# Final RMSNorm moved to token-major form: PSUM transposes, row sums on ScalarE, broadcast final gain, output scaling split over ScalarE and VectorE

A Trainium2 kernel in raw Bass, reviewed for correctness before it was run.

## The reference

~~~python
import jax, jax.numpy as jnp
from jax import lax
import numpy as np
D_MODEL = 1024
BATCH = 1
SEQ = 128
DEPTH = 2
DEC_BATCH = 1
DEC_SEQ = 128
PAST_LEN = 128
GRID_W = 64
N_EVEN = (DEPTH + 1) // 2
N_ODD = DEPTH // 2
POOL_WINDOWS = (2, 4, 8, 16)
POOL_GROUPS = 4
POOL_GROUP_DIM = D_MODEL // 8
POOL_DIM = POOL_GROUPS * POOL_GROUP_DIM
HEAD_DIM = 64
N_Q_HEADS = (D_MODEL // 2) // HEAD_DIM
N_KV_HEADS = 2
Q_PER_KV = N_Q_HEADS // N_KV_HEADS
Q_DIM = N_Q_HEADS * HEAD_DIM
KV_DIM = N_KV_HEADS * HEAD_DIM
ATTN_WINDOW = 128
ATTN_BLOCK = 128
ATTN_SCALE = HEAD_DIM ** -0.5
ROPE_BASE = 10000.0
ROPE_AXIS_DIM = HEAD_DIM // 2
IN_AB = POOL_DIM + Q_DIM + 2 * KV_DIM
MIX_AB = POOL_DIM + Q_DIM
CONV_DIM = D_MODEL
CONV_WIDTH = 31
N_GROUPS = 4
EXPERTS_PER_GROUP = 4
N_EXPERTS = N_GROUPS * EXPERTS_PER_GROUP
TOP_K_IN_GROUP = 2
EXPERT_HIDDEN = D_MODEL // 2
EPS = 1e-6
NEG_BIG = -1e30
kernel_name = "hybrid_pool_swa_conformer_hmoe_dit_step"
def rmsnorm(x, g):
    xf = x.astype(jnp.float32)
    y = xf * lax.rsqrt(jnp.mean(xf * xf, axis=-1, keepdims=True) + EPS)
    return (y * g.astype(jnp.float32)).astype(x.dtype)
def layernorm(x, g, b):
    xf = x.astype(jnp.float32)
    mu = jnp.mean(xf, axis=-1, keepdims=True)
    var = jnp.mean(jnp.square(xf - mu), axis=-1, keepdims=True)
    y = (xf - mu) * lax.rsqrt(var + EPS) * g.astype(jnp.float32) + b.astype(jnp.float32)
    return y.astype(x.dtype)
def modulation(cond, w_ada, b_ada):
    m = jax.nn.silu(cond) @ w_ada + b_ada
    return jnp.split(m[:, None, :], 6, axis=-1)
def centred_mean(u, window):
    n = u.shape[1]
    lo = window // 2
    hi = window - lo - 1
    uf = u.astype(jnp.float32)
    cs = jnp.concatenate([jnp.zeros_like(uf[:, :1]), jnp.cumsum(uf, axis=1)], axis=1)
    t = jnp.arange(n)
    start = jnp.clip(t - lo, 0, n)
    end = jnp.clip(t + hi + 1, 0, n)
    total = cs[:, end] - cs[:, start]
    count = (end - start).astype(jnp.float32)[None, :, None]
    return (total / count).astype(u.dtype)
def pool_mixer(u, w_pool, pool_scale):
    b, n, _ = u.shape
    ug = u.reshape(b, n, POOL_GROUPS, POOL_GROUP_DIM)
    pooled = jnp.stack([centred_mean(ug[:, :, g], w) - ug[:, :, g]
                        for g, w in enumerate(POOL_WINDOWS)], axis=2)
    mixed = jnp.einsum('bngc,gcd->bngd', pooled, w_pool)
    return mixed.reshape(b, n, POOL_DIM) * pool_scale
def axial_rope_tables(n):
    rows = n // GRID_W
    t = jnp.arange(rows * GRID_W)
    row = (t // GRID_W).astype(jnp.float32)
    col = (t % GRID_W).astype(jnp.float32)
    inv = ROPE_BASE ** (-jnp.arange(0, ROPE_AXIS_DIM, 2, dtype=jnp.float32) / ROPE_AXIS_DIM)
    def table(p):
        ang = p[:, None] * inv[None, :]
        ang = jnp.concatenate([ang, ang], axis=-1)
        return jnp.cos(ang)[None, :, None, :], jnp.sin(ang)[None, :, None, :]
    return table(row), table(col)
def rotate(x, cos, sin):
    half = x.shape[-1] // 2
    rot = jnp.concatenate([-x[..., half:], x[..., :half]], axis=-1)
    return x * cos + rot * sin
def apply_axial_rope(x, tables):
    (cr, sr), (cc, sc) = tables
    xf = x.astype(jnp.float32)
    xr = rotate(xf[..., :ROPE_AXIS_DIM], cr, sr)
    xc = rotate(xf[..., ROPE_AXIS_DIM:], cc, sc)
    return jnp.concatenate([xr, xc], axis=-1).astype(x.dtype)
def split_ab(proj):
    b, n, _ = proj.shape
    a = proj[..., :POOL_DIM]
    q = proj[..., POOL_DIM:POOL_DIM + Q_DIM].reshape(b, n, N_Q_HEADS, HEAD_DIM)
    k = proj[..., POOL_DIM + Q_DIM:POOL_DIM + Q_DIM + KV_DIM].reshape(b, n, N_KV_HEADS, HEAD_DIM)
    v = proj[..., POOL_DIM + Q_DIM + KV_DIM:].reshape(b, n, N_KV_HEADS, HEAD_DIM)
    return a, q, k, v
def sink_logits(sink, shape):
    s = sink.astype(jnp.float32).reshape((1,) * (len(shape) - 4) + (N_KV_HEADS, Q_PER_KV, 1, 1))
    return jnp.broadcast_to(s, shape[:-1] + (1,))
def context_attention(q, k, v, sink):
    b, l = q.shape[0], q.shape[1]
    qg = q.reshape(b, l, N_KV_HEADS, Q_PER_KV, HEAD_DIM)
    s = jnp.einsum('bqhgd,bkhd->bhgqk', qg, k).astype(jnp.float32) * ATTN_SCALE
    p = jax.nn.softmax(jnp.concatenate([s, sink_logits(sink, s.shape)], axis=-1), axis=-1)[..., :-1]
    o = jnp.einsum('bhgqk,bkhd->bqhgd', p.astype(v.dtype), v)
    return o.reshape(b, l, Q_DIM)
def latent_window_attention(q, k, v, ck, cv, sink):
    b, n = q.shape[0], q.shape[1]
    nb = n // ATTN_BLOCK
    lc = ck.shape[1]
    qb = q.reshape(b, nb, ATTN_BLOCK, N_KV_HEADS, Q_PER_KV, HEAD_DIM)
    def band(x):
        xp = jnp.pad(x, ((0, 0), (ATTN_BLOCK, ATTN_BLOCK), (0, 0), (0, 0)))
        xp = xp.reshape(b, nb + 2, ATTN_BLOCK, N_KV_HEADS, HEAD_DIM)
        return jnp.concatenate([xp[:, :-2], xp[:, 1:-1], xp[:, 2:]], axis=2)
    kw, vw = band(k), band(v)
    blk = jnp.arange(nb)[:, None]
    qpos = blk * ATTN_BLOCK + jnp.arange(ATTN_BLOCK)[None, :]
    kpos = (blk - 1) * ATTN_BLOCK + jnp.arange(3 * ATTN_BLOCK)[None, :]
    valid = ((jnp.abs(qpos[:, :, None] - kpos[:, None, :]) <= ATTN_WINDOW)
             & (kpos[:, None, :] >= 0) & (kpos[:, None, :] < n))
    s_loc = jnp.einsum('bnqhgd,bnkhd->bnhgqk', qb, kw).astype(jnp.float32) * ATTN_SCALE
    s_loc = jnp.where(valid[None, :, None, None], s_loc, NEG_BIG)
    s_ctx = jnp.einsum('bnqhgd,bkhd->bnhgqk', qb, ck).astype(jnp.float32) * ATTN_SCALE
    p = jax.nn.softmax(jnp.concatenate([s_loc, s_ctx, sink_logits(sink, s_loc.shape)], axis=-1), axis=-1)
    wl = 3 * ATTN_BLOCK
    p_loc = p[..., :wl].astype(v.dtype)
    p_ctx = p[..., wl:wl + lc].astype(v.dtype)
    o = (jnp.einsum('bnhgqk,bnkhd->bnqhgd', p_loc, vw)
         + jnp.einsum('bnhgqk,bkhd->bnqhgd', p_ctx, cv))
    return o.reshape(b, n, Q_DIM)
def even_mixer_context(h, w_in, w_pool, pool_scale, sink, w_out):
    a, q, k, v = split_ab(h @ w_in)
    y = jnp.concatenate([pool_mixer(a, w_pool, pool_scale), context_attention(q, k, v, sink)], axis=-1)
    return y @ w_out, k, v
def even_mixer_latent(h, ck, cv, w_in, w_pool, pool_scale, sink, w_out):
    a, q, k, v = split_ab(h @ w_in)
    tables = axial_rope_tables(h.shape[1])
    q = apply_axial_rope(q, tables)
    k = apply_axial_rope(k, tables)
    y = jnp.concatenate([pool_mixer(a, w_pool, pool_scale),
                         latent_window_attention(q, k, v, ck, cv, sink)], axis=-1)
    return y @ w_out
def conformer_conv(h, w1, b1, w_dw, b_dw, ln_g, ln_b, w2, b2):
    u = h @ w1 + b1
    u = u[..., :CONV_DIM] * jax.nn.sigmoid(u[..., CONV_DIM:])
    u = lax.conv_general_dilated(u, w_dw[:, None, :], window_strides=(1,),
                                 padding=[(CONV_WIDTH // 2, CONV_WIDTH // 2)],
                                 dimension_numbers=('NWC', 'WIO', 'NWC'),
                                 feature_group_count=CONV_DIM) + b_dw
    u = jax.nn.silu(layernorm(u, ln_g, ln_b))
    return u @ w2 + b2
def hierarchical_moe(h, w_grp, w_exp, w1, w3, w2):
    b, n, d = h.shape
    t = h.reshape(b * n, d)
    g_prob = jax.nn.softmax((t @ w_grp).astype(jnp.float32), axis=-1)
    g_idx = jnp.argmax(g_prob, axis=-1)
    g_w = jnp.take_along_axis(g_prob, g_idx[:, None], axis=-1)
    e_logits = jnp.einsum('td,gde->tge', t, w_exp).astype(jnp.float32)
    e_logits = jnp.take_along_axis(e_logits, g_idx[:, None, None], axis=1)[:, 0]
    top_v, top_i = lax.top_k(e_logits, TOP_K_IN_GROUP)
    e_w = jax.nn.softmax(top_v, axis=-1) * g_w
    expert = g_idx[:, None] * EXPERTS_PER_GROUP + top_i
    gate = jnp.sum(jax.nn.one_hot(expert, N_EXPERTS, dtype=jnp.float32) * e_w[..., None], axis=1)
    hg = jnp.einsum('td,edf->tef', t, w1)
    hu = jnp.einsum('td,edf->tef', t, w3)
    a = jax.nn.silu(hg) * hu * gate[..., None].astype(t.dtype)
    y = jnp.einsum('tef,efd->td', a, w2)
    return y.reshape(b, n, d)
def setup_inputs(seed: int = 0) -> dict:
    key = jax.random.key(seed)
    ks = iter(jax.random.split(key, 40))
    def nrm(shape, scale):
        return jax.random.normal(next(ks), shape, jnp.float32) * scale
    D = D_MODEL
    return {
        "x_prompt": nrm((BATCH, SEQ, D), 1.0),
        "x_sample": nrm((DEC_BATCH, DEC_SEQ, D), 1.0),
        "cache_k": nrm((DEC_BATCH, N_EVEN, PAST_LEN, N_KV_HEADS, HEAD_DIM), 1.0),
        "cache_v": nrm((DEC_BATCH, N_EVEN, PAST_LEN, N_KV_HEADS, HEAD_DIM), 1.0),
        "c": nrm((DEC_BATCH, D), 1.0),
        "c_ctx": nrm((D,), 1.0),
        "w_ada": nrm((DEPTH, D, 6 * D), 0.5 * D ** -0.5),
        "b_ada": nrm((DEPTH, 6 * D), 0.02),
        "norm_mix_g": 1.0 + nrm((DEPTH, D), 0.05),
        "norm_ffn_g": 1.0 + nrm((DEPTH, D), 0.05),
        "w_in_ab": nrm((N_EVEN, D, IN_AB), D ** -0.5),
        "pool_w": nrm((N_EVEN, POOL_GROUPS, POOL_GROUP_DIM, POOL_GROUP_DIM), POOL_GROUP_DIM ** -0.5),
        "pool_scale": 1.0 + nrm((N_EVEN, POOL_DIM), 0.1),
        "attn_sink": nrm((N_EVEN, N_Q_HEADS), 0.5),
        "w_out_ab": nrm((N_EVEN, MIX_AB, D), MIX_AB ** -0.5),
        "conv_w1": nrm((N_ODD, D, 2 * CONV_DIM), D ** -0.5),
        "conv_b1": nrm((N_ODD, 2 * CONV_DIM), 0.02),
        "conv_dw": nrm((N_ODD, CONV_WIDTH, CONV_DIM), CONV_WIDTH ** -0.5),
        "conv_dw_b": nrm((N_ODD, CONV_DIM), 0.02),
        "conv_ln_g": 1.0 + nrm((N_ODD, CONV_DIM), 0.05),
        "conv_ln_b": nrm((N_ODD, CONV_DIM), 0.02),
        "conv_w2": nrm((N_ODD, CONV_DIM, D), CONV_DIM ** -0.5),
        "conv_b2": nrm((N_ODD, D), 0.02),
        "router_grp": nrm((DEPTH, D, N_GROUPS), D ** -0.5),
        "router_exp": nrm((DEPTH, N_GROUPS, D, EXPERTS_PER_GROUP), D ** -0.5),
        "moe_w1": nrm((DEPTH, N_EXPERTS, D, EXPERT_HIDDEN), D ** -0.5),
        "moe_w3": nrm((DEPTH, N_EXPERTS, D, EXPERT_HIDDEN), D ** -0.5),
        "moe_w2": nrm((DEPTH, N_EXPERTS, EXPERT_HIDDEN, D), EXPERT_HIDDEN ** -0.5),
        "final_g": 1.0 + nrm((D,), 0.05),
    }
def reference(x_prompt, x_sample, cache_k, cache_v, c, c_ctx, w_ada, b_ada, norm_mix_g, norm_ffn_g,
              w_in_ab, pool_w, pool_scale, attn_sink, w_out_ab, conv_w1, conv_b1, conv_dw, conv_dw_b,
              conv_ln_g, conv_ln_b, conv_w2, conv_b2, router_grp, router_exp, moe_w1, moe_w3, moe_w2,
              final_g):
    def channel_mixer(x, l, shift, scale, gate):
        h = rmsnorm(x, norm_ffn_g[l]) * (1 + scale) + shift
        return x + gate * hierarchical_moe(h, router_grp[l], router_exp[l], moe_w1[l], moe_w3[l], moe_w2[l])
    def odd_mixer(h, o):
        return conformer_conv(h, conv_w1[o], conv_b1[o], conv_dw[o], conv_dw_b[o],
                              conv_ln_g[o], conv_ln_b[o], conv_w2[o], conv_b2[o])
    x = x_prompt
    ks, vs = [], []
    for l in range(DEPTH):
        sh1, sc1, g1, sh2, sc2, g2 = modulation(c_ctx[None, :], w_ada[l], b_ada[l])
        h = rmsnorm(x, norm_mix_g[l]) * (1 + sc1) + sh1
        if l % 2 == 0:
            e = l // 2
            y, k, v = even_mixer_context(h, w_in_ab[e], pool_w[e], pool_scale[e], attn_sink[e], w_out_ab[e])
            ks.append(k)
            vs.append(v)
        else:
            y = odd_mixer(h, l // 2)
        x = x + g1 * y
        x = channel_mixer(x, l, sh2, sc2, g2)
    y_prompt = rmsnorm(x, final_g)
    state_k = jnp.stack(ks, axis=1)
    state_v = jnp.stack(vs, axis=1)
    x = x_sample
    for l in range(DEPTH):
        sh1, sc1, g1, sh2, sc2, g2 = modulation(c, w_ada[l], b_ada[l])
        h = rmsnorm(x, norm_mix_g[l]) * (1 + sc1) + sh1
        if l % 2 == 0:
            e = l // 2
            y = even_mixer_latent(h, cache_k[:, e], cache_v[:, e], w_in_ab[e], pool_w[e], pool_scale[e],
                                  attn_sink[e], w_out_ab[e])
        else:
            y = odd_mixer(h, l // 2)
        x = x + g1 * y
        x = channel_mixer(x, l, sh2, sc2, g2)
    y_sample = rmsnorm(x, final_g)
    return (y_prompt, y_sample, state_k, state_v)
_drawn_inputs = setup_inputs
def setup_inputs(seed=0):
    import zlib
    import numpy as np
    out = dict(_drawn_inputs(seed))
    spreads = {}
    factors = {'cache_k': 3.814,
     'cache_v': 3.112,
     'attn_sink': 38.298,
     'conv_b1': 8.0,
     'conv_dw_b': 6.477,
     'conv_ln_g': 4.683,
     'conv_ln_b': 8.0,
     'conv_b2': 6.939}
    for name, (base, spread) in spreads.items():
        noise = np.random.default_rng([zlib.crc32(name.encode()), seed]).standard_normal(out[name].shape)
        drawn = base * np.exp(spread * noise) if base else spread * noise
        out[name] = __import__('jax').numpy.asarray(drawn.astype(out[name].dtype))
    for name, factor in factors.items():
        out[name] = (out[name] * factor).astype(out[name].dtype)
    return out
~~~

## The kernel before

This version passed the check below.

Parts that the change does not touch are left out, as marked.

~~~python
from contextlib import ExitStack
import numpy as np
import concourse.bass as bass
from concourse import mybir
from concourse.bass import IndirectOffsetOnAxis
P = 128
ALU = mybir.AluOpType
ACT = mybir.ActivationFunctionType
F32 = mybir.dt.float32
AX = mybir.AxisListType
D = 1024
DC = D // P
TG = 128
NT = 2 * TG
HD = 64
NH = 8
NE = 16
FF = 512
FC = FF // P
EPS = 1e-6
SCALE = HD ** -0.5
TAPS = 31
HALF = TAPS // 2
UL = TG + 2 * HALF
WINDOWS = (2, 4, 8, 16)
APAD = 8
AL = TG + 2 * APAD
PE_CHUNKS = (4, 5, 6, 7)
TAP_CHUNKS = 4
QUAD = 4
QUADS = (TAPS + 1) // QUAD
QL = TG + TAPS + 1 - QUAD
STAGGER = 15
GLU_AT = (15, 24, 32, 41, 50, 59, 70)
# ... lines 35 to 45 left out
SLOTS = 6
PAIRS = NE // 2
CAP = 64
LIMITS = (CAP + 0.5, 2 * CAP + 0.5)
TW = 512
C_ID, C_ROT, C_COS, C_SIN, C_CNT, C_SEL, C_IOTA, C_UPPER, C_FIRST, C_QUAD = (
    0, 128, 256, 384, 512, 1024, 1036, 1164, 1292, 1296)
C_TOKEN = 1296 + P // QUAD
C_ROW = C_TOKEN + 2
C_W = C_ROW + 2
NOWHERE = 2 * NT
FETCHED = NE // 2 - 1
ROWS = 2 * NT
NO_ROW = 2 * ROWS
SENT = 6
V_NMIX, V_NFFN, V_FIN, V_CB1, V_DWB, V_LNG, V_LNB, V_CB2, V_PSC, V_CCTX, V_C = (
    0, 16, 32, 40, 56, 64, 72, 80, 88, 92, 100)
V_ROWS = 108
# ... lines 64 to 68 left out
ADA_ROOT = (ada_keys(0, 5), ada_keys(1, 5))
ADA_ROUTE_0 = ada_keys(1, 0, 1)
ADA_CONV = ada_keys(1, 2, 3)
ADA_LAYERNORM = ada_keys(1, 4)
ADA_GROUPS = (ADA_SCALE_0, ADA_SHIFT_0, ADA_PROJ_0, ADA_SOFTMAX_0, ADA_ROUTE_0, ADA_ROOT[0], ADA_LAYERNORM,
              ADA_CONV, ADA_ROOT[1])
ADA = {key: n for n, keys in enumerate(ADA_GROUPS) for key in keys}
ADA_MOST = max(len(keys) for keys in ADA_GROUPS)
# ... lines 77 to 82 left out
STREAM = weight_stream()
TILE = {key: n for n, key in enumerate(STREAM)}
SPARE, BENCH, BACK, ONCE = SLOTS, SLOTS + 1, SLOTS + 2, SLOTS + 3
ONCE_KEY = ADA_PROJ_0[0]
# ... lines 87 to 111 left out
SLOT, TURN, BEFORE = place_tiles()
def backbone(nc, x_prompt, x_sample, cache_k, cache_v, c, c_ctx, w_ada, b_ada, norm_mix_g, norm_ffn_g,
# ... lines 114 to 116 left out
    with ExitStack() as ctx:
        def sb(name, shape, dt=F32):
            return ctx.enter_context(nc.sbuf_tensor(name, shape, dt))
        def sem(name):
            return ctx.enter_context(nc.semaphore(name))
        ps = ctx.enter_context(nc.psum_tensor("ps", [P, 8, 512], F32))
# ... lines 123 to 196 left out
        pick_gate = work[:, 2 * P:4 * P].rearrange("p (g j) -> p g j", g=2)
        spread = work[:, 4 * P:6 * P]
        hsel = work[:, 6 * P:14 * P].rearrange("p (k j) -> p k j", k=DC)
        sil = work[:, 14 * P:18 * P]
        hid = work[:, 18 * P:22 * P]
        hidT = work[:, 22 * P:26 * P].rearrange("p (f j) -> p f j", f=FC)
        ysel = work[:, 26 * P:34 * P]
        hperm = work[:, 6 * P:22 * P].rearrange("p (k t) -> p k t", k=DC)
        hsel_more = work[:, 34 * P:42 * P].rearrange("p (k j) -> p k j", k=DC)
        spread_more = work[:, 46 * P:48 * P]
        gate_diag = work[:, 34 * P:38 * P].rearrange("p (n t) -> p n t", n=4)
        gatebc = work[:, 38 * P:42 * P].rearrange("p (u t) -> p u t", u=2)
        dense_act = [work[:, a * P:(a + 2) * P] for a in (34, 36, 44, 46)]
        htok = xtok
        hrows = part[:, :, :].rearrange("p n c -> p (n c)")
        row_at = sb("row_at", [P, 1], mybir.dt.int32)
        zero = work[:, 6144 - NT:6144]
        eps = sb("eps", [P, 1])
        early = sb("early", [P, 1])
        mean4 = sb("mean4", [P, 2, TG])
        lg = sb("lg", [P, 2, 20])
        r1 = sb("r1", [P, 2, 16])
        rg = sb("rg", [P, 12, 2, 4])
        rs = sb("rs", [P, 12, 2])
        send = sb("send", [P, 2, 2, NE])
        target, gate = send[:, :, 0, :], send[:, :, 1, :]
        row_gate = sb("row_gate", [P, 1])
        sent_at = [sb(f"sent_at{n}", [P, 1], mybir.dt.int32) for n in range(2)]
        slot = sb("slot", [P, 2, NE + 2])
        mask = sb("mask", [P, 2, NE])
        crowd = sb("crowd", [P, PAIRS])
        rest = sb("rest", [P, 2, 2])
        over = sb("over", [P, PAIRS])
        path = sb("path", [P, PAIRS], mybir.dt.int32)
        ident = cst[:, C_ID:C_ID + P]
        rot = cst[:, C_ROT:C_ROT + P]
        cos = cst[:, C_COS:C_COS + P]
        sin = cst[:, C_SIN:C_SIN + P]
        sel = cst[:, C_SEL:C_SEL + 2 * ADA_MOST]
        first = cst[:, C_FIRST:C_FIRST + 4]
        quad_id = cst[:, C_QUAD:C_QUAD + P // QUAD]
        token = cst[:, C_TOKEN:C_TOKEN + 2]
        token_row = cst[:, C_ROW:C_ROW + 2]
        iota = cst[:, C_IOTA:C_IOTA + 2 * CAP]
        upper = cst[:, C_UPPER:C_UPPER + P]
        icnt = cst[:, C_CNT:C_CNT + 4 * P].rearrange("p (w t) -> p w t", w=4)
        slot_full = [sem(f"slot_full{s}") for s in range(SLOTS + 4)]
        front_full = [sem(f"front_full_{w}") for w in ("w1", "w3", "w2")]
        tiles_used = sem("tiles_used")
        s_x = sem("s_x")
        s_cst = sem("s_cst")
        s_rows = sem("s_rows")
        s_rows_conv = sem("s_rows_conv")
        s_rows_dw = sem("s_rows_dw")
        rows_clear = sem("rows_clear")
        pads_ready = sem("pads_ready")
        qtap_ready = sem("qtap_ready")
        shift_ready = sem("shift_ready")
        dw_turned = sem("dw_turned")
        dw_ready = sem("dw_ready")
        s_kv = sem("s_kv")
        s_fill = sem("s_fill")
        s_xt = sem("s_xt")
        s_vt = sem("s_vt")
        s_prep = sem("s_prep")
        s_vec = sem("s_vec")
        s_csil = sem("s_csil")
        small_issued = sem("small_issued")
# ... lines 265 to 288 left out
        pt_done = sem("pt_done")
        pt_ready = sem("pt_ready")
        pv_done = sem("pv_done")
        pooled_ready = sem("pooled_ready")
        pool_done = sem("pool_done")
        pool_mixed = sem("pool_mixed")
        heads_mixed = sem("heads_mixed")
        glu_done = sem("glu_done")
        sig_ready = sem("sig_ready")
        u_ready = sem("u_ready")
        tap_done = sem("tap_done")
        mean_done = sem("mean_done")
        mean_ready = sem("mean_ready")
        cent_ready = sem("cent_ready")
        csq_ready = sem("csq_ready")
        var_done = sem("var_done")
        croot_ready = sem("croot_ready")
        cn_ready = sem("cn_ready")
        cs_ready = sem("cs_ready")
        yb_ready = sem("yb_ready")
        route_done = sem("route_done")
        gexp_in = sem("gexp_in")
        gexp_out = sem("gexp_out")
        slot_ready = sem("slot_ready")
        y_zeroed = sem("y_zeroed")
        mask_ready = sem("mask_ready")
        rank_done = sem("rank_done")
        htok_done = sem("htok_done")
        htok_ready = sem("htok_ready")
        pick_ready = [sem(f"pick_ready_round{r}") for r in range(2)]
        spread_done = [sem(f"spread_done_round{r}") for r in range(2)]
        spread_ready = [sem(f"spread_ready_round{r}") for r in range(2)]
        h_stored = sem("h_stored")
        zero_ready = sem("zero_ready")
        s_zero = sem("s_zero")
        y_sent = sem("y_sent")
        y_back = [sem(f"y_back{g}") for g in range(2)]
        y_summed = sem("y_summed")
        at_done = sem("at_done")
        at_ready = sem("at_ready")
        rows_in = sem("rows_in")
        gather_done = [sem(f"gather_done_{r}") for r in ("round0", "round1", "again")]
        hsel_lo = [sem(f"hsel_lo_{r}") for r in ("round0", "round1", "again")]
# ... lines 332 to 374 left out
        SOURCE = {
# ... lines 376 to 381 left out
        LAST_IN = ("in", 0, 2)
        LAST_FREE = ("w3", 1, 2 * SENT + 1)
# ... lines 384 to 394 left out
        def _(sp):
# ... lines 396 to 405 left out
            for g, x in enumerate((x_prompt, x_sample)):
                sp.dma_start(xtok[:, g, :], x[0]).then_inc(s_x, 16)
            sp.wait_ge(small_issued, 2)
            for key in STREAM[:TILE["w1", 0, 0]]:
                load(key)
            def load_experts(l):
                first = TILE["w1", l, 0]
                def expert_tile(i, t, expert, half=None):
                    n = first + SLOTS * i + t
                    rows = FC if t >= 4 else DC
# ... lines 416 to 451 left out
        def _(pe):
# ... lines 453 to 1023 left out
            for n in range(2):
                key = ("cw2", 1, n)
                landed(pe, key)
                w = wtile(key)
                for m in range(DC):
                    for k in range(FC):
                        if m == 0:
                            pe.wait_ge(cs_ready, FC * n + k + 1)
                        last = mm(psx[:, m, :], w[:, k, m * P:(m + 1) * P], hT[:, FC * n + k, :],
                                  n == 0 and k == 0 and m % 2 == 0, n == 1 and k == FC - 1)
                    if n == 1 and m in (1, 3, 5):
                        last.then_inc(y_done[2], 1)
                    if n == 1 and m == DC - 2:
                        for k in range(DC // 2):
                            norm_sum(3, k)
                last.then_inc(tiles_used, 1)
                if n == 0:
                    pe.wait_ge(mod_taken, 7)
                    ada_turn(ADA_CONV)
            norm_sums(3, DC // 2)
            moe(1, 3)
            norm_sums(4)
            for g in range(2):
                for k in range(DC):
                    pe.wait_ge(hpre_ready, DC * (4 + g) + k + 1)
                    last = nc.tensor.transpose(ps[:, 2 * g + k // 4, (k % 4) * P:(k % 4 + 1) * P],
                                               hT[:, k, g * TG:(g + 1) * TG], ident)
                    if k % 4 == 3:
                        last.then_inc(out_t, 1)
            last_bb = nc.cur_bb
            pe.br("pe_end")
            for l in range(2):
                for i in range(PAIRS):
                    crowded(l, i)
            nc.switch_bb("pe_end", parent=last_bb)
        @block.scalar
        def _(act):
            def vrow(at, src):
                n = src.shape[0] // P
                act.dma_start(rows_v[at:at + n, :], src.rearrange("(r p) -> r p", p=P)).then_inc(s_rows, 16)
            act.dma_start(cst[:, :], shape_consts).then_inc(s_cst, 16)
            vrow(V_CCTX, c_ctx)
            vrow(V_C, c[0])
            act.dma_start(rows_v[V_NMIX:V_NMIX + 16, :],
                          norm_mix_g.rearrange("l (r p) -> (l r) p", p=P)).then_inc(s_rows, 16)
            act.dma_start(rows_v[V_NFFN:V_NFFN + 16, :],
                          norm_ffn_g.rearrange("l (r p) -> (l r) p", p=P)).then_inc(s_rows, 16)
            vrow(V_FIN, final_g)
# ... lines 1072 to 1078 left out
            for k in range(DC):
                act.wait_ge(x_ready, k + 1)
                nc.scalar.activation(sq[:, k, :], xT[:, k, :], ACT.Square).then_inc(sq_ready, 1)
            act.wait_ge(s_vec, 1)
            act.wait_ge(s_fill, 1)
            nc.scalar.activation(csil[:, :, 2 * ADA_MOST - 2:2 * ADA_MOST].rearrange("p k g -> p g k"), vec[:, V_CCTX:V_CCTX + 2 * DC].rearrange("p (g k) -> p g k", g=2),
                                 ACT.Silu).then_inc(s_csil, 1)
            def load_sqrt():
                nc.scalar.activation(early[:, :], eps[:, :], ACT.Sqrt)
            def squares(n, start, stop):
                for k in range(start, stop):
                    act.wait_ge(x_ready, DC * n + k + 1)
                    nc.scalar.activation(sq[:, k, :], xT[:, k, :], ACT.Square).then_inc(sq_ready, 1)
            def norm_act(n, shift, meanwhile=None, start=0):
                if start == 0:
                    load_sqrt()
                if n:
                    squares(n, start, DC)
                act.wait_ge(ss_done, n + 1)
                nc.scalar.activation(root[:, :], ps_norm, ACT.Sqrt, bias=eps[:, 0:1],
                                     scale=1.0 / D).then_inc(root_ready, 1)
                if meanwhile is not None:
                    meanwhile()
# ... lines 1102 to 1105 left out
                for k in range(DC):
                    act.wait_ge(hpre_ready, DC * n + k + 1)
                    for g in range(2):
                        last = nc.scalar.activation(hT[:, k, g * TG:(g + 1) * TG], hT[:, k, g * TG:(g + 1) * TG],
                                                    ACT.Identity, bias=mod[:, shift[0], shift[1] + k, g:g + 1])
                    last.then_inc(h_ready, 1)
            def take_part(keys):
                n = ADA[keys[0]]
                used(act, keys[-1])
                if n >= 2:
                    act.wait_ge(mod_done, n - 1)
                nc.scalar.activation(part[:, n % 2, :], ps_part, ACT.Copy).then_inc(part_ready, 1)
            def take_first_parts():
                take_part(ADA_SCALE_0)
# ... lines 1120 to 1124 left out
            nc.scalar.activation(apad[:, :, :, APAD:APAD + TG],
                                 psx[:, 0:4, :].rearrange("p c (g t) -> p c g t", g=2), ACT.Copy).then_inc(a_ready, 1)
            act.wait_ge(qkv_done, 1)
            nc.scalar.activation(kvctx[:, :], ps[:, 5, 0:2 * P], ACT.Copy).then_inc(kv_ready, 1)
            act.wait_ge(kv_ready, 1)
            act.dma_start(state_k[0, 0].rearrange("t h d -> t (h d)"), kvctx[:, 0:P]).then_inc(s_out, 16)
# ... lines 1131 to 1134 left out
            for h in range(NH):
                nc.scalar.activation(probs[:, h, :], ps[:, h // 4, (h % 4) * P:(h % 4 + 1) * P], ACT.Exp,
                                     bias=nmax[:, 0, h:h + 1], scale=SCALE,
                                     accum_out=rsum[:, 0, h:h + 1]).then_inc(exp_ready, 1)
            for h in range(NH):
                nc.scalar.activation(probs[:, 8 + 2 * h:10 + 2 * h, :],
                                     ps[:, 2 + h // 2, (h % 2) * NT:(h % 2 + 1) * NT].rearrange(
                                         "p (s k) -> p s k", s=2), ACT.Exp,
                                     bias=nmax[:, 1, h:h + 1], scale=SCALE,
                                     accum_out=rsum[:, 1, h:h + 1]).then_inc(exp_ready, 1)
            act.wait_ge(nmax_ready, 2)
            nc.scalar.activation(esink[:, :, :], esink[:, :, :], ACT.Exp).then_inc(exp_ready, 1)
            take_part(ADA_ROUTE_0)
            for b in (1, 3, 5):
                act.wait_ge(pt_done, b + 1)
                nc.scalar.activation(probsT[:, 4 * b:4 * b + 4, :], ps[:, b, :], ACT.Copy).then_inc(pt_ready, 1)
            act.wait_ge(pv_done, 1)
            nc.scalar.activation(mixT[:, 4:8, :], psx[:, 0:4, :], ACT.Copy).then_inc(heads_mixed, 1)
            norm_act(1, (0, 24))
            take_part(ADA_ROOT[0])
            def take_low(which, count):
                act.wait_ge(gather_done[which], 2 * count + 1)
                nc.scalar.activation((hsel_more if which == 1 else hsel)[:, 0:4, :], ps[:, 4, :].rearrange("p (k j) -> p k j", k=4),
                                     ACT.Copy).then_inc(hsel_lo[which], 1)
            def compact(l, i, r):
                n = i + l * PAIRS
# ... lines 1161 to 1165 left out
                nc.scalar.activation(hidT[:, 0:2, :], ps[:, 6, 0:2 * P].rearrange("p (f j) -> p f j", f=2),
                                     ACT.Copy).then_inc(hidT_lo[r], 1)
                give_low(l, i, r)
            def give_low(l, i, r):
# ... lines 1170 to 1173 left out
                if is_sent(l, i, r):
                    act.wait_ge(spread_ready[0], n + 1)
                    nc.scalar.activation(ysel[:, 0:512], ps[:, 4, :], ACT.Identity,
                                         scale=row_gate[:, 0:1]).then_inc(ysel_lo[r], 1)
                else:
                    nc.scalar.activation(ysel[:, 0:512], ps[:, 4, :], ACT.Copy).then_inc(ysel_lo[r], 1)
            def both(l, i):
                n = i + l * PAIRS
# ... lines 1182 to 1185 left out
                nc.scalar.activation(hidT[:, 0:2, :], ps[:, 4, 0:2 * P].rearrange("p (f j) -> p f j", f=2),
                                     ACT.Copy).then_inc(hidT_lo[1], 1)
                act.wait_ge(hid_done[0], n * 2 + 1)
                act.wait_ge(hid_ready[1], n * 2 + 2)
                nc.scalar.activation(sil, ps[:, 6, :], ACT.Silu).then_inc(sil_ready[0], 1)
                act.wait_ge(ysel_done[1], 2 * n + 1)
                if l == 1:
                    act.wait_ge(y_sent, 16 * min(i, SENT))
                nc.scalar.activation(ysel[:, 0:512], ps[:, 4, :], ACT.Copy).then_inc(ysel_lo[1], 1)
                act.wait_ge(turn_done[0], n * 2 + 1)
                nc.scalar.activation(hidT[:, 0:2, :], ps[:, 6, 0:2 * P].rearrange("p (f j) -> p f j", f=2),
                                     ACT.Copy).then_inc(hidT_lo[0], 1)
                take_low(0, n + 1)
                give_low(l, i, 0)
# ... lines 1200 to 1237 left out
            def moe_act(l):
                if l == 1:
                    act.wait_ge(s_zero, 16)
                for b in range(4):
                    act.wait_ge(htok_done, 4 * l + b + 1)
                    rows = slice((b % 2) * 64, (b % 2 + 1) * 64)
                    nc.scalar.activation(htok[:, b // 2, :].rearrange("t (k p) -> t k p", k=DC)[:, :, rows],
                                         ps[:, b, :].rearrange("t (p k) -> t k p", k=DC),
                                         ACT.Copy).then_inc(htok_ready, 1)
                for b in range(4):
                    act.wait_ge(htok_ready, 4 * l + b + 1)
# ... lines 1249 to 1273 left out
            def sigmoid(m):
                act.wait_ge(glu_done, m + 1)
                nc.scalar.activation(sq[:, m, :], ps[:, m % 6, NT:2 * NT], ACT.Sigmoid,
                                     bias=vec[:, V_CB1 + DC + m:V_CB1 + DC + m + 1]).then_inc(sig_ready, 1)
            def shifts(j):
                k = PE_CHUNKS[j]
# ... lines 1280 to 1295 left out
            for j, k in enumerate(PE_CHUNKS):
                act.wait_ge(dconv_done, j + 1)
                nc.scalar.activation(conv[:, k, :], ps[:, 2 + j, 0:NT], ACT.Identity,
                                     bias=vec[:, V_DWB + k:V_DWB + k + 1]).then_inc(dconv_ready, 1)
            act.wait_ge(mean_done, 1)
            nc.scalar.activation(mean[:, :], ps[:, 0, 0:NT], ACT.Copy, scale=1.0 / D).then_inc(mean_ready, 1)
            load_sqrt()
            for k in range(DC):
                act.wait_ge(cent_ready, k + 1)
                nc.scalar.activation(sq[:, k, :], conv[:, k, :], ACT.Square).then_inc(csq_ready, 1)
            act.wait_ge(var_done, 1)
            nc.scalar.activation(root[:, :], ps[:, 1, 0:NT], ACT.Sqrt, bias=eps[:, 0:1],
                                 scale=1.0 / D).then_inc(croot_ready, 1)
            for k in range(DC):
                act.wait_ge(cn_ready, k + 1)
                nc.scalar.activation(hT[:, k, :], conv[:, k, :], ACT.Silu, bias=vec[:, V_LNB + k:V_LNB + k + 1],
                                     scale=vec[:, V_LNG + k:V_LNG + k + 1]).then_inc(cs_ready, 1)
            take_part(ADA_CONV)
            for k in range(DC):
                if k == DC // 2 + 1:
                    load_sqrt()
                    squares(3, 0, DC // 2)
                product(act, y_done[2], "cw2", 1, k)
                nc.scalar.activation(sq[:, k, :], psx[:, k, :], ACT.Identity,
                                     bias=vec[:, V_CB2 + k:V_CB2 + k + 1]).then_inc(yb_ready, 1)
            norm_act(3, (1, 24), start=DC // 2)
            take_part(ADA_ROOT[1])
            moe_act(1)
            norm_act(4, None)
            for b in range(3):
                act.wait_ge(out_t, b + 1)
                nc.scalar.activation(xtok[:, b // 2, (b % 2) * 512:(b % 2 + 1) * 512], ps[:, b, :],
                                     ACT.Copy).then_inc(out_ready[b], 1)
            last_bb = nc.cur_bb
            act.br("act_end")
            for l in range(2):
                for i in range(PAIRS):
                    crowded(l, i)
            nc.switch_bb("act_end", parent=last_bb)
        @block.gpsimd
        def _(pool):
            def vrow(at, src):
                n = src.shape[0] // P
                pool.dma_start(rows_v[at:at + n, :], src.rearrange("(r p) -> r p", p=P)).then_inc(s_rows_conv, 16)
            nc.gpsimd.memset(rows_q[:, :, :, :], 0.0).then_inc(rows_clear, 1)
            vrow(V_CB1, conv_b1[0])
            vrow(V_DWB, conv_dw_b[0])
            vrow(V_LNG, conv_ln_g[0])
            vrow(V_LNB, conv_ln_b[0])
            vrow(V_CB2, conv_b2[0])
            vrow(V_PSC, pool_scale[0])
            pool.wait_ge(rows_clear, 1)
            pool.dma_start(rows_dw[:, :], conv_dw[0, :, 0:D // 2]).then_inc(s_rows_dw, 16)
            whole = QUAD * (QUADS - 1)
            for j in range(QUAD):
                s = QUADS if j < TAPS - whole else QUADS - 1
                pool.dma_start(rows_q[0:s, :, j, :],
                               conv_dw[0, j:j + QUAD * (s - 1) + 1:QUAD, D // 2:D].rearrange(
                                   "s (n c) -> s n c", c=P // QUAD)).then_inc(s_rows_dw, 16)
            pool.dma_start(cktok[:, :], cache_k[0, 0].rearrange("t h d -> t (h d)")).then_inc(s_kv, 16)
            pool.dma_start(cvtok[:, :], cache_v[0, 0].rearrange("t h d -> t (h d)")).then_inc(s_kv, 16)
            pool.dma_start(poolw[:, :, :], pool_w[0].rearrange("g c d -> c g d")).then_inc(s_kv, 16)
            pool.sem_inc(small_issued, 1)
            nc.gpsimd.memset(csil[:, :, :], 0.0).then_inc(s_fill, 1)
# ... lines 1360 to 1362 left out
            nc.gpsimd.memset(apad[:, :, :, :], 0.0).then_inc(s_fill, 1)
            pool.wait_ge(a_ready, 1)
            src, at = apad, 0
            for n in range(4):
# ... lines 1367 to 1369 left out
                nc.gpsimd.tensor_tensor(dst[:, n:4, :, 0:length], src[:, n:4, :, 0:length],
                                        src[:, n:4, :, step:step + length], ALU.add).then_inc(s_pool, 1)
                pool.wait_ge(s_pool, 3 * n + 1)
                lo = APAD - WINDOWS[n] // 2
                nc.gpsimd.tensor_tensor(mean4[:, :, :], dst[:, n, :, lo:lo + TG],
                                        icnt[:, n:n + 1, :].to_broadcast([P, 2, TG]), ALU.mult).then_inc(s_pool, 1)
                pool.wait_ge(s_pool, 3 * n + 2)
                last = nc.gpsimd.tensor_tensor(apad[:, n, :, APAD:APAD + TG], mean4[:, :, :],
                                               apad[:, n, :, APAD:APAD + TG], ALU.subtract).then_inc(s_pool, 1)
                pool.wait_ge(s_pool, 3 * n + 3)
                src = dst
            pool.sem_inc(pooled_ready, 1)
            def send_rows(i):
                n = i + PAIRS
                pool.wait_ge(ysel_lo[0], n + 1)
                pool.wait_ge(ysel_hi[0], n + 1)
                nc.gpsimd.indirect_dma_start(yrows, IndirectOffsetOnAxis(ap=sent_at[i % 2][:, 0:1], axis=0), ysel, None,
                                             bounds_check=ROWS - 1, oob_is_err=False).then_inc(y_sent, 16)
            def fetch_rows(l):
                for g in range(2):
                    pool.wait_ge(htok_ready, 4 * l + 2 * g + 2)
                    pool.dma_start(hbuf[l][g * TG:(g + 1) * TG, :], htok[:, g, :]).then_inc(h_stored, 16)
                pool.wait_ge(h_stored, 32 * (l + 1))
                for i in range(1, PAIRS):
                    q = i - 1 + l * FETCHED
                    pool.wait_ge(at_ready, q + 1)
                    pool.wait_ge(gather_done[0], 2 * (i + l * PAIRS))
                    nc.gpsimd.indirect_dma_start(hrows, None, hbuf[l], IndirectOffsetOnAxis(ap=row_at[:, 0:1], axis=0),
                                                 bounds_check=NT - 1, oob_is_err=False).then_inc(rows_in, 16)
                    if l == 1 and 2 <= i:
                        send_rows(i - 2)
            fetch_rows(0)
            pool.wait_ge(round_done[0], PAIRS)
            pool.wait_ge(s_out, 32)
            for u in ushift:
                nc.gpsimd.memset(u[:, :, :, 0:HALF], 0.0)
                last = nc.gpsimd.memset(u[:, :, :, HALF + TG - QUAD + 1:QL], 0.0)
            last.then_inc(pads_ready, 1)
            pool.wait_ge(round_done[0], PAIRS)
            nc.gpsimd.memset(zero, 0.0).then_inc(zero_ready, 1)
            pool.wait_ge(zero_ready, 1)
            pool.dma_start(yrows.rearrange("(p k) (j n) -> p (k j) n", p=P, n=NT),
                           zero.unsqueeze(1).to_broadcast([P, 4 * ROWS // P, NT])).then_inc(s_zero, 16)
            pool.wait_ge(s_zero, 16)
            fetch_rows(1)
            used(pool, LAST_FREE)
            pool.wait_ge(y_sent, 16 * SENT)
            for g in range(2):
                for c in range(2):
                    a = c * NT + g * TG
                    pool.dma_start(back_rows[:, c, g, :], yrows[a:a + TG, :]).then_inc(y_back[g], 16)
        @block.vector
        def _(dve):
            chain = [0]
            V = nc.vector
            def link(ins):
                chain[0] += 1
                ins.then_inc(s_dve, 1)
                dve.wait_ge(s_dve, chain[0])
            def take_mod(l, p0, p1):
                dve.wait_ge(mod_done, ADA["ada", l, 2 * p1 - 1] + 1)
                a, b = 8 * p0, 8 * p1
                link(V.tensor_tensor(mod[:, l, a:b, :], ps_ada[:, a:b, :],
                                     bias[:, l, a:b].unsqueeze(2).to_broadcast([P, b - a, 2]), ALU.add))
                for which, p, v in ((0, 1, V_NMIX), (1, 4, V_NFFN)):
# ... lines 1435 to 1439 left out
            def norm_root(n):
                dve.wait_ge(root_ready, n + 1)
                link(V.reciprocal(rstd[:, :], root[:, :]))
            def norm_dve(n, g_of):
                norm_root(n)
                norm_rows(n, g_of)
            def norm_rows(n, g_of):
                for k in range(DC):
                    for g in range(2):
                        t = slice(g * TG, (g + 1) * TG)
                        last = V.scalar_tensor_tensor(out=hT[:, k, t], in0=xT[:, k, t], scalar=g_of(k, g),
                                                      in1=rstd[:, t], op0=ALU.mult, op1=ALU.mult)
                    last.then_inc(hpre_ready, 1)
            def residual(n, y, l, part, ready):
                for k in range(DC):
                    ready(k)
                    for g in range(2):
                        t = slice(g * TG, (g + 1) * TG)
                        last = V.scalar_tensor_tensor(out=xT[:, k, t], in0=y[:, k, t],
                                                      scalar=mod[:, l, 8 * part + k, g:g + 1],
                                                      in1=xT[:, k, t], op0=ALU.mult, op1=ALU.add)
                    last.then_inc(x_ready, 1)
            for k in range(DC):
                dve.wait_ge(s_xt, k // 2 + 1)
                V.tensor_copy(xT[:, k, :], psx[:, k, :]).then_inc(x_ready, 1)
            dve.wait_ge(s_vt, 1)
            V.tensor_copy(vec[:, :], ps[:, 4, 0:V_ROWS]).then_inc(s_vec, 1)
            V.tensor_copy(bias[:, :, :], ps[:, 4, 128:224].rearrange("p (l m) -> p l m", l=2))
            V.tensor_copy(sink[:, :], ps[:, 4, 256:256 + NH])
# ... lines 1469 to 1499 left out
            link(V.tensor_tensor(rt2[:, 4, :], ps[:, 4, 0:P], sin, ALU.mult))
            V.tensor_tensor(qT[:, :, TG:NT], rt[:, 0:4, :], rt2[:, 0:4, :], ALU.add).then_inc(qk_ready, 1)
            link(V.tensor_tensor(kT[:, 0, TG:NT], rt[:, 4, :], rt2[:, 4, :], ALU.add))
            V.tensor_copy(kT[0:64, 1, TG:NT], kT[64:128, 0, TG:NT])
# ... lines 1504 to 1508 left out
            link(V.scalar_tensor_tensor(out=nmax[:, :, :], in0=smax[:, :, :], scalar=SCALE,
                                        in1=sink[:, :].unsqueeze(1).to_broadcast([P, 2, NH]),
                                        op0=ALU.mult, op1=ALU.max))
            V.tensor_scalar(nmax[:, :, :], nmax[:, :, :], -1.0, None, ALU.mult).then_inc(nmax_ready, 1)
            dve.wait_ge(nmax_ready, 1)
            V.tensor_tensor(esink[:, :, :], nmax[:, :, :], sink[:, :].unsqueeze(1).to_broadcast([P, 2, NH]),
                            ALU.add).then_inc(nmax_ready, 1)
            dve.wait_ge(exp_ready, 17)
            link(V.tensor_tensor(rden[:, :, :], rsum[:, :, :], esink[:, :, :], ALU.add))
# ... lines 1518 to 1829 left out
            def glu(m):
                dve.wait_ge(sig_ready, m + 1)
                gates = sq[:, m, :].rearrange("p (g t) -> p g t", g=2)
                V.scalar_tensor_tensor(out=upad[:, m, :, HALF:HALF + TG] if m < TAP_CHUNKS else gates,
                                       in0=ps[:, m % 6, 0:NT].rearrange("p (g t) -> p g t", g=2),
                                       scalar=vec[:, V_CB1 + m:V_CB1 + m + 1], in1=gates,
                                       op0=ALU.add, op1=ALU.mult).then_inc(u_ready, 1)
            count = [0]
            upto = [0] * TAP_CHUNKS
            def tap(k, t):
                if t == 0:
                    dve.wait_ge(u_ready, k + 1)
                    V.tensor_scalar(cv[k], upad[:, k, :, 0:TG], dw[:, k, 0:1], vec[:, V_DWB + k:V_DWB + k + 1],
                                    ALU.mult, ALU.add).then_inc(tap_done, 1)
                else:
                    dve.wait_ge(tap_done, upto[k])
                    V.scalar_tensor_tensor(out=cv[k], in0=upad[:, k, :, t:t + TG], scalar=dw[:, k, t:t + 1],
                                           in1=cv[k], op0=ALU.mult, op1=ALU.add).then_inc(tap_done, 1)
                count[0] += 1
                upto[k] = count[0]
# ... lines 1850 to 1853 left out
                    glu(GLU_AT.index(n) + 1)
                if n < 2 * TAPS:
                    tap(2 * (n // TAPS), n % TAPS)
                if n >= STAGGER:
                    tap(2 * ((n - STAGGER) // TAPS) + 1, (n - STAGGER) % TAPS)
            dve.wait_ge(dconv_done, 1)
            quad_taps(3, 0, 4)
            assert upto == last_tap
            dve.wait_ge(mean_ready, 1)
            for k in range(DC):
                V.tensor_tensor(conv[:, k, :], conv[:, k, :], mean[:, :], ALU.subtract).then_inc(cent_ready, 1)
            dve.wait_ge(croot_ready, 1)
            link(V.reciprocal(rstd[:, :], root[:, :]))
            for k in range(DC):
                V.tensor_tensor(conv[:, k, :], conv[:, k, :], rstd[:, :], ALU.mult).then_inc(cn_ready, 1)
            take_mod(1, 2, 4)
            residual(3, sq, 1, 2, lambda k: dve.wait_ge(yb_ready, k + 1))
            norm_dve(3, lambda k, g: gain[:, 1, 1, k, g:g + 1])
            route(1)
            experts(1)
            residual(4, psx, 1, 5, lambda k: banks(1, k))
            dve.wait_ge(root_ready, 5)
            for g in range(2):
                t = slice(g * TG, (g + 1) * TG)
                link(V.reciprocal(rstd[:, t], root[:, t]))
                for k in range(DC):
                    V.scalar_tensor_tensor(out=hT[:, k, t], in0=xT[:, k, t], scalar=vec[:, V_FIN + k:V_FIN + k + 1],
                                           in1=rstd[:, t], op0=ALU.mult, op1=ALU.mult).then_inc(hpre_ready, 1)
            dve.wait_ge(out_t, 4)
            V.tensor_copy(xtok[:, 1, 512:1024], ps[:, 3, :]).then_inc(out_ready[3], 1)
            last_bb = nc.cur_bb
            dve.br("dve_end")
            for l in range(2):
                for i in range(PAIRS):
                    crowded(l, i)
            nc.switch_bb("dve_end", parent=last_bb)
def shape_constants():
    t = np.zeros((P, C_W), np.float32)
    t[:, C_ID:C_ID + P] = np.eye(P, dtype=np.float32)
    axis, half = HD // 2, HD // 4
    for d in range(P):
        j = d % axis
        if j < half:
            t[d + half, C_ROT + d] = -1.0
        else:
            t[d - half, C_ROT + d] = 1.0
    inv = (10000.0 ** (-np.arange(0, axis, 2, dtype=np.float32) / axis)).astype(np.float32)
    tok = np.arange(TG)
    pos = {0: (tok // 64).astype(np.float32), 1: (tok % 64).astype(np.float32)}
    for d in range(P):
        ang = pos[(d % HD) // axis] * inv[d % half]
# ... lines 1905 to 1912 left out
    t[:, C_QUAD:C_QUAD + P // QUAD] = np.tile(np.eye(P // QUAD, dtype=np.float32), (QUAD, 1))
# ... lines 1914 to 1921 left out
INPUTS = ("x_prompt", "x_sample", "cache_k", "cache_v", "c", "c_ctx", "w_ada", "b_ada", "norm_mix_g",
# ... lines 1923 to 1925 left out
OUTPUTS = (("y_prompt", (1, TG, D)), ("y_sample", (1, TG, D)), ("state_k", (1, 1, TG, 2, HD)),
           ("state_v", (1, 1, TG, 2, HD)))
def kernel(**inputs):
# ... lines 1929 to 1932 left out
    for name in INPUTS:
        a = np.ascontiguousarray(inputs[name])
        arrays[f"in_{name}"] = a
        args.append(nc.dram_tensor(f"in_{name}", a.shape, mybir.dt.from_np(a.dtype), kind="ExternalInput").ap())
    arrays["in_shape_consts"] = shape_constants()
    args.append(nc.dram_tensor("in_shape_consts", (P, C_W), F32, kind="ExternalInput").ap())
    args.append([nc.dram_tensor(f"hbuf{l}", (NT, D), F32, kind="Internal").ap() for l in range(2)])
    args.append(nc.dram_tensor("yrows", (ROWS, D), F32, kind="Internal").ap())
    for name, shape in OUTPUTS:
        args.append(nc.dram_tensor(f"out_{name}", shape, F32, kind="ExternalOutput").ap())
# ... lines 1943 to 1946 left out
~~~

## The change

The last normalisation no longer reduces over channels with matmuls before transposing. TensorE transposes each residual chunk into banks 4 to 7 as soon as it is ready, and ScalarE squares each half row with `accum_out` to get the per-token sum. VectorE meanwhile multiplies the low halves by the broadcast `final_g`. Once the root and reciprocal exist, ScalarE scales the low halves and VectorE finishes the high halves, which shortens the kernel's tail.

~~~diff
--- before.py
+++ after.py
@@ -214,8 +214,13 @@
         eps = sb("eps", [P, 1])
         early = sb("early", [P, 1])
         mean4 = sb("mean4", [P, 2, TG])
         lg = sb("lg", [P, 2, 20])
+        fin_high = sb("fin_high", [P, TW])
+        half_sum = sb("half_sum", [P, 2, 2])
+        token_sum = sb("token_sum", [P, 2])
+        token_root = sb("token_root", [P, 2])
+        token_rstd = sb("token_rstd", [P, 2])
         r1 = sb("r1", [P, 2, 16])
         rg = sb("rg", [P, 12, 2, 4])
         rs = sb("rs", [P, 12, 2])
         send = sb("send", [P, 2, 2, NE])
@@ -239,8 +244,9 @@
         token_row = cst[:, C_ROW:C_ROW + 2]
         iota = cst[:, C_IOTA:C_IOTA + 2 * CAP]
         upper = cst[:, C_UPPER:C_UPPER + P]
         icnt = cst[:, C_CNT:C_CNT + 4 * P].rearrange("p (w t) -> p w t", w=4)
+        fin_low = cst[:, C_CNT:C_CNT + TW]
         slot_full = [sem(f"slot_full{s}") for s in range(SLOTS + 4)]
         front_full = [sem(f"front_full_{w}") for w in ("w1", "w3", "w2")]
         tiles_used = sem("tiles_used")
         s_x = sem("s_x")
@@ -306,8 +312,9 @@
         cn_ready = sem("cn_ready")
         cs_ready = sem("cs_ready")
         yb_ready = sem("yb_ready")
         route_done = sem("route_done")
+        s_fin = sem("s_fin")
         gexp_in = sem("gexp_in")
         gexp_out = sem("gexp_out")
         slot_ready = sem("slot_ready")
         y_zeroed = sem("y_zeroed")
@@ -1041,14 +1048,13 @@
                     pe.wait_ge(mod_taken, 7)
                     ada_turn(ADA_CONV)
             norm_sums(3, DC // 2)
             moe(1, 3)
-            norm_sums(4)
-            for g in range(2):
-                for k in range(DC):
-                    pe.wait_ge(hpre_ready, DC * (4 + g) + k + 1)
-                    last = nc.tensor.transpose(ps[:, 2 * g + k // 4, (k % 4) * P:(k % 4 + 1) * P],
-                                               hT[:, k, g * TG:(g + 1) * TG], ident)
+            for k in range(DC):
+                pe.wait_ge(x_ready, DC * 4 + k + 1)
+                for g in range(2):
+                    last = nc.tensor.transpose(ps[:, 4 + 2 * g + k // 4, (k % 4) * P:(k % 4 + 1) * P],
+                                               xT[:, k, g * TG:(g + 1) * TG], ident)
                     if k % 4 == 3:
                         last.then_inc(out_t, 1)
             last_bb = nc.cur_bb
             pe.br("pe_end")
@@ -1320,13 +1326,20 @@
                                      bias=vec[:, V_CB2 + k:V_CB2 + k + 1]).then_inc(yb_ready, 1)
             norm_act(3, (1, 24), start=DC // 2)
             take_part(ADA_ROOT[1])
             moe_act(1)
-            norm_act(4, None)
-            for b in range(3):
-                act.wait_ge(out_t, b + 1)
-                nc.scalar.activation(xtok[:, b // 2, (b % 2) * 512:(b % 2 + 1) * 512], ps[:, b, :],
-                                     ACT.Copy).then_inc(out_ready[b], 1)
+            load_sqrt()
+            for n, (h, g) in enumerate(((0, 0), (0, 1), (1, 0), (1, 1))):
+                act.wait_ge(out_t, n + 1)
+                nc.scalar.activation(sq[:, 2 * n:2 * n + 2, :].rearrange("p k t -> p (k t)"), ps[:, 4 + 2 * g + h, :],
+                                     ACT.Square, accum_out=half_sum[:, h, g:g + 1]).then_inc(sq_ready, 1)
+            act.wait_ge(ss_done, 5)
+            nc.scalar.activation(token_root[:, :], token_sum[:, :], ACT.Sqrt, bias=eps[:, 0:1],
+                                 scale=1.0 / D).then_inc(root_ready, 1)
+            act.wait_ge(hpre_ready, 4 * DC + 3)
+            for g in range(2):
+                nc.scalar.activation(xtok[:, g, 0:TW], xtok[:, g, 0:TW], ACT.Copy,
+                                     scale=token_rstd[:, g:g + 1]).then_inc(out_ready[2 * g], 1)
             last_bb = nc.cur_bb
             act.br("act_end")
             for l in range(2):
                 for i in range(PAIRS):
@@ -1409,8 +1422,11 @@
             nc.gpsimd.memset(zero, 0.0).then_inc(zero_ready, 1)
             pool.wait_ge(zero_ready, 1)
             pool.dma_start(yrows.rearrange("(p k) (j n) -> p (k j) n", p=P, n=NT),
                            zero.unsqueeze(1).to_broadcast([P, 4 * ROWS // P, NT])).then_inc(s_zero, 16)
+            for half, rows in enumerate((fin_low, fin_high[:, :])):
+                pool.dma_start(rows, final_g[half * TW:(half + 1) * TW].unsqueeze(0).to_broadcast([P, TW])).then_inc(
+                    s_fin, 16)
             pool.wait_ge(s_zero, 16)
             fetch_rows(1)
             used(pool, LAST_FREE)
             pool.wait_ge(y_sent, 16 * SENT)
@@ -1871,17 +1887,20 @@
             norm_dve(3, lambda k, g: gain[:, 1, 1, k, g:g + 1])
             route(1)
             experts(1)
             residual(4, psx, 1, 5, lambda k: banks(1, k))
+            dve.wait_ge(s_fin, 32)
+            for g in range(2):
+                dve.wait_ge(out_t, g + 1)
+                V.tensor_tensor(xtok[:, g, 0:TW], ps[:, 4 + 2 * g, :], fin_low, ALU.mult).then_inc(hpre_ready, 1)
+            dve.wait_ge(sq_ready, 4 * DC + 4)
+            V.tensor_tensor(token_sum[:, :], half_sum[:, 0, :], half_sum[:, 1, :], ALU.add).then_inc(ss_done, 1)
             dve.wait_ge(root_ready, 5)
+            V.reciprocal(token_rstd[:, :], token_root[:, :]).then_inc(hpre_ready, 1)
+            dve.wait_ge(hpre_ready, 4 * DC + 3)
             for g in range(2):
-                t = slice(g * TG, (g + 1) * TG)
-                link(V.reciprocal(rstd[:, t], root[:, t]))
-                for k in range(DC):
-                    V.scalar_tensor_tensor(out=hT[:, k, t], in0=xT[:, k, t], scalar=vec[:, V_FIN + k:V_FIN + k + 1],
-                                           in1=rstd[:, t], op0=ALU.mult, op1=ALU.mult).then_inc(hpre_ready, 1)
-            dve.wait_ge(out_t, 4)
-            V.tensor_copy(xtok[:, 1, 512:1024], ps[:, 3, :]).then_inc(out_ready[3], 1)
+                V.scalar_tensor_tensor(out=xtok[:, g, TW:D], in0=ps[:, 5 + 2 * g, :], scalar=token_rstd[:, g:g + 1],
+                                       in1=fin_high[:, :], op0=ALU.mult, op1=ALU.mult).then_inc(out_ready[2 * g + 1], 1)
             last_bb = nc.cur_bb
             dve.br("dve_end")
             for l in range(2):
                 for i in range(PAIRS):
~~~

## The check

The check is the build for the chip, then a run in the instruction-level simulator with its race detector on. The run must end, and the outputs must be finite and agree with the reference within bounds. The ways it can end:

A. it passes
B. a data race: two accesses to the same memory (SBUF, PSUM or DRAM) that nothing orders, a PSUM bank conflict among them
C. a semaphore race: a wait that different increments can meet, or an increment or clear that is not ordered with a wait and can change what the wait sees
D. deadlock or hang: instructions wait on each other for ever, whether the build finds the cycle, the simulator stops, or the run times out
E. NaN or inf turns up in an output or on the way
F. wrong values: finite, but they differ from the reference by more than the check allows
G. a read of memory that was never written or still holds another tile's data, or an access out of bounds
H. the build refuses the kernel: no space, an operand or instruction that the hardware rules do not allow, or a check of the builder such as low-precision accumulation
I. the chip stops the program with an error

## The review, before the run

**Semaphore counts**
- `x_ready`: eight initial copies and four residuals give 40. TensorE waits for 33 to 40, one chunk at a time. Safe.
- `out_t`: with k outer and g inner, the increments mark banks 4, 6, 5, 7. ScalarE's order (0,0), (0,1), (1,0), (1,1) reads `4 + 2 * g + h`, which is 4, 6, 5, 7. Match.
- `sq_ready`: four earlier norms give 32 and the new squares give 36. VectorE waits for `4 * DC + 4`. Match.
- `ss_done`: TensorE supplies 1 to 4 and VectorE the fifth. The fifth follows the fourth through `root_ready`, so no other increment can satisfy ScalarE's wait for 5.
- `hpre_ready`: 32, plus two products, plus the reciprocal, is 35. ScalarE and VectorE both wait for `4 * DC + 3`. Match.
- `root_ready` reaches 5, and `s_fin` reaches 32 from two DMAs with one wait for the total.
- `out_ready[2 * g]` covers low halves and `out_ready[2 * g + 1]` high halves, the same b//2, b%2 layout as before.

**SBUF buffers**
- `fin_low` covers columns 512 to 1023 of `cst`, which is `icnt`. Its visible readers are the Pool products, and Pool waits for them through `s_pool` before it issues the DMA.
- `xtok` is also `htok`. Its TensorE reads precede the transposes. Its store to `hbuf` finishes under `h_stored`, before the gathers that feed the experts. VectorE's write after `out_t` is therefore ordered.
- `sq` is rewritten only after `out_t`, later than the old `squares(4)`.
- The in-place ScalarE scale of `xtok[:, g, 0:TW]` follows VectorE's write through `hpre_ready`.
- `token_sum`, `token_root` and `token_rstd` each have a semaphore between writer and reader.
- `half_sum` is used like the existing `rsum` accumulator output.

**PSUM against earlier work**
- The residual appears to read banks 0 to 3 through `psx`, while the transposes write 4 to 7. Expert reads of 4 to 7 should be ordered by the last pair's `ysel` handshakes and by `x_ready`.
- While ScalarE reads bank 4 or 6, TensorE writes only other banks, so write against read is clean.

**Least trusted place: banks 4 and 6 have two readers**
- ScalarE runs `ACT.Square` on `ps[:, 4 + 2 * g + h, :]` after `act.wait_ge(out_t, n + 1)`. For n = 0 and 1 these are banks 4 and 6.
- VectorE runs `V.tensor_tensor(xtok[:, g, 0:TW], ps[:, 4 + 2 * g, :], fin_low, ALU.mult)` after `dve.wait_ge(out_t, g + 1)`. These are the same two banks, released by the same increments.
- No edge runs between the two reads. `dve.wait_ge(sq_ready, 4 * DC + 4)` comes only after both products, and ScalarE's first wait on these products is after its squares.
- The Trainium skill's PSUM page says two engines on one bank and quadrant collide even when both only read. Both accesses span all 128 partitions.
- In likely timing, ScalarE finishes banks 4 and 6 while VectorE is still on residual chunks 4 to 7. That is luck rather than order, and an order-based detector would not credit it.
- The visible older code keeps the two engines apart. `glu` waits for `sig_ready` before reading the bank that `sigmoid` read, and the old tail gave ScalarE banks 0 to 2 and VectorE bank 3.
- Waiting for `sq_ready >= 4 * DC + g + 1` before each product would order the pair. The high halves in banks 5 and 7 already have that order.

**Build and numerics**
- `fin_high` adds 2 KiB per partition, and placing `fin_low` over `icnt` hints that space is limited.
- `ACT.Copy` with a per-partition scale is new in the visible code, where `ACT.Identity` carried that form.
- The formula, sqrt(sum/D + eps) then reciprocal then gain, matches the reference.

The main uncertainty is whether the detector counts two reads as a bank conflict.

Chances: A 34%, B 53%, C 2%, D 1%, E 1%, F 2%, G 1%, H 5%, I 1%.

Forecast: B

## The result

The version failed with a data race.

~~~text
PsumBankConflict: PSUM bank conflict (core 0): Activation READ(ps) and the earlier DVE READ(ps) both use PSUM bank 4, partitions 0-31, and nothing orders them: the earlier instruction is DVE instruction #647 and engine Activation is only synchronized with DVE instructions through #638. Two engines may not access one 2048-byte PSUM bank within the same 32-partition quadrant at the same time, reads included and whether or not their bytes overlap (here partitions 0-127 on DVE and 0-127 on Activation): the bank is one single-ported RAM per partition and the hardware does not arbitrate. On trn2 the NEFF runs to completion and NRT reports TRAINIUM_NC_ERROR_TYPE_PSUM_COLLISION (NRT_EXEC_COMPLETED_WITH_ERR, code 1004), a colliding read can return corrupted data and a colliding Activation or DVE write is mostly dropped; measured for every pairing of a PE write, an Activation read or write and a DVE read or write in one block, clean across quadrants and across banks. Order the two with a semaphore wait, or put them on different banks. (neuron-cc's scheduler fences such pairs, in a pass concourse does not run; Tile serializes the accesses to each PSUM bank.)
Prior Instruction I-16273 : DVE TensorTensor wait:S[out_t]>=1 out=[dt.float32@xtok_set:[[2048, 128], [1, 512]]] in=[dt.float32@ps_set+2048:[[4096, 128], [1, 512]], dt.float32@cst_set+512:[[1332, 128], [1, 512]]] op=AluOpType.mult  update:S[hpre_ready]++1
Current Instruction I-13336 : ACT Activation wait:S[out_t]>=1 out=[dt.float32@back_set+2048:[[4096, 128], [1, 512]], dt.float32@half_sum_set:[[4, 128], [1, 1]]] in=[dt.float32@ps_set+2048:[[4096, 128], [1, 512]], 0, 1, 0] func=ActivationFunctionType.Square  update:S[sq_ready]++1
~~~

## The repair

A later version passed the same check. Against the failing version:

~~~diff
--- before.py
+++ after.py
@@ -1884,19 +1884,19 @@
                 V.tensor_tensor(conv[:, k, :], conv[:, k, :], rstd[:, :], ALU.mult).then_inc(cn_ready, 1)
             take_mod(1, 2, 4)
             residual(3, sq, 1, 2, lambda k: dve.wait_ge(yb_ready, k + 1))
             norm_dve(3, lambda k, g: gain[:, 1, 1, k, g:g + 1])
             route(1)
             experts(1)
             residual(4, psx, 1, 5, lambda k: banks(1, k))
             dve.wait_ge(s_fin, 32)
             for g in range(2):
-                dve.wait_ge(out_t, g + 1)
+                dve.wait_ge(sq_ready, 4 * DC + g + 1)
                 V.tensor_tensor(xtok[:, g, 0:TW], ps[:, 4 + 2 * g, :], fin_low, ALU.mult).then_inc(hpre_ready, 1)
             dve.wait_ge(sq_ready, 4 * DC + 4)
             V.tensor_tensor(token_sum[:, :], half_sum[:, 0, :], half_sum[:, 1, :], ALU.add).then_inc(ss_done, 1)
             dve.wait_ge(root_ready, 5)
             V.reciprocal(token_rstd[:, :], token_root[:, :]).then_inc(hpre_ready, 1)
             dve.wait_ge(hpre_ready, 4 * DC + 3)
             for g in range(2):
                 V.scalar_tensor_tensor(out=xtok[:, g, TW:D], in0=ps[:, 5 + 2 * g, :], scalar=token_rstd[:, g:g + 1],
                                        in1=fin_high[:, :], op0=ALU.mult, op1=ALU.mult).then_inc(out_ready[2 * g + 1], 1)
~~~

## Why

**The fault**

The new tail gives two engines the same transposed bank and releases both with one semaphore. On ScalarE the loop waits with `act.wait_ge(out_t, n + 1)` and then squares `ps[:, 4 + 2 * g + h, :]`. On VectorE the loop waits with `dve.wait_ge(out_t, g + 1)` and then multiplies `ps[:, 4 + 2 * g, :]` by `fin_low`.

On the first trip of each loop ScalarE has (h, g) = (0, 0) and VectorE has g = 0. Both read bank 4 and both wait for `out_t` to reach 1. The message shows this: both operands are `ps_set+2048`. A bank is 512 float32 elements, so 2048 is the start of bank 4. Both instructions carry `wait:S[out_t]>=1` and cover 128 partitions.

TensorE's increment orders its transposes before each reader. It orders neither reader against the other. After its squares ScalarE next waits on `ss_done`. VectorE waits for `sq_ready` only after both products. No edge joins the two reads.

The instruction numbers agree. Through `out_t` ScalarE knows only what TensorE had waited for: `x_ready` for chunk 3, which is VectorE's residual up to k = 3. Chunks 4 to 7 add two VectorE instructions each, eight in all, and the product is the ninth. The message gives #638 and #647, a gap of nine. This fits if waits are not numbered.

The second trip has the same shape: n = 1 and g = 1 both read bank 6 after `out_t` reaches 2. The check stopped at bank 4, so a report on bank 6 is not run. Banks 5 and 7 were already ordered, because VectorE reads them after `sq_ready` has reached 36.

**The repair**

One line changes: `dve.wait_ge(out_t, g + 1)` becomes `dve.wait_ge(sq_ready, 4 * DC + g + 1)`. The four earlier norms leave `sq_ready` at 32. Square n = 0 in bank 4 raises it to 33, and square n = 1 in bank 6 raises it to 34. Each product therefore starts only after ScalarE has finished with that bank.

Dropping the `out_t` wait loses nothing. The square itself waited for `out_t`, so TensorE's writes stay ordered before the product at one remove. The order of `xtok`'s last TensorE reads against VectorE's new write survives in the same way.

No cycle arises. In ScalarE's code all four squares come before `act.wait_ge(ss_done, 5)`, its first wait on anything VectorE does after the residual.

This is a cure. The two reads can no longer overlap, where before nothing kept them apart. The new buffers, the `final_g` broadcast over `icnt`, the scaled `ACT.Copy` and the bank order of the transposes had no part in the failure. All are unchanged in the version that passes.

**What is not settled**

The evidence does not show whether the two reads overlapped in simulated time or were merely unordered. What the longer wait costs in time is not run.

## On a chip

Yes, if the two reads meet in time. The Trainium skill's page on PSUM reports that a ScalarE read and a VectorE read of one bank and quadrant raise `PSUM_COLLISION`, end the run with status 1004 and mostly return wrong data, which here could spoil the row sums or the low half of the output. Whether this kernel's timing brings them together on a chip is not run.

## The review in hindsight

The forecast of B was right, and the place named as least trusted is the place the tool reported. The deciding step was to list the readers of each new bank, notice that ScalarE and VectorE both start on bank 4 at `out_t` 1, and look for an edge between them. The wait it suggested, `sq_ready >= 4 * DC + g + 1`, is the repair's line.

One remark lacks support: "In likely timing, ScalarE finishes banks 4 and 6 while VectorE is still on residual chunks 4 to 7." The message lists VectorE's read as the earlier one and ScalarE's as the current one. The order of release was counted, but ScalarE's own work beforehand was not, so the sentence should have stopped at saying that nothing orders the two.

The 34% left on a pass rested mainly on doubt that two reads count as a conflict. The skill page cited in the review had already answered that for the chip, with reads against reads measured. What that left of the doubt was the detector's rule.

## What to carry to other kernels

When a change adds a second consumer of a PSUM bank and quadrant on another engine, order the two consumers against each other, even if both only read. A shared "producer is done" semaphore orders each reader after the writer but does not by itself order one reader after the other. List the readers per bank and per trip, and chain the later reader on the earlier reader's completion count. Before dropping the later reader's own wait on the producer, check that the earlier reader waited for every producer write that the later one reads.
